# A change to a kernel

A Trainium2 kernel in Tile. Each change is traced through the code before it is run; then its result is given, and at the end why.

## The inputs

From the reference program:

~~~python
D_MODEL = 1024
BATCH = 1
SEQ = 256
DEPTH = 1
NSA_HEADS = 8
NSA_KV_GROUPS = 2
NSA_HEADS_PER_GROUP = NSA_HEADS // NSA_KV_GROUPS
NSA_HEAD_DIM = 64
CMP_BLOCK = 32
CMP_STRIDE = 16
CMP_RATIO = CMP_BLOCK // CMP_STRIDE
CMP_HIDDEN = 256
SLC_BLOCK = 64
SLC_TOPK = 16
WINDOW = 512
Q_BLOCK = 128
GLA_HEADS = 4
GLA_KEY_DIM = 64
GLA_VAL_DIM = 128
GLA_RANK = 16
GLA_TAU = 16.0
GLA_CHUNK = 64
MOE_GROUPS = 4
MOE_EXPERTS_PER_GROUP = 8
MOE_N_EXPERTS = MOE_GROUPS * MOE_EXPERTS_PER_GROUP
MOE_TOPK = 2
MOE_D_FF = 512
ROPE_THETA = 10000.0
EPS = 1e-6
NEG_INF = -1e30
FORCED_SCORE = 1e4
NSA_Q_W = NSA_HEADS * NSA_HEAD_DIM
NSA_KV_W = NSA_KV_GROUPS * NSA_HEAD_DIM
GLA_QK_W = GLA_HEADS * GLA_KEY_DIM
GLA_V_W = GLA_HEADS * GLA_VAL_DIM
IN_SPLITS = (NSA_Q_W,) + (NSA_KV_W,) * 6 + (3 * NSA_HEADS, GLA_QK_W, GLA_QK_W, GLA_V_W, GLA_RANK, GLA_V_W, D_MODEL, D_MODEL)
IN_WIDTH = sum(IN_SPLITS)
DEPTH_2 = 2
GRID_W = 64
CTX_LEN = 256
NORM_EPS = 1e-6
HEAD_DIM = 64
A_HEADS = 8
def setup_inputs(seed=0):
    out = dict(first_inputs(seed))
    for name, value in second_inputs(seed + 1).items():
        if name != "x":
            out[name + "_2"] = value
    return out
def setup_inputs(seed=0):
    import zlib
    import numpy as np
    out = dict(_drawn_inputs(seed))
    spreads = {}
    factors = {'cmp_pos_k': 8.0,
     'cmp_b1_k': 8.0,
     'cmp_b2_k': 8.0,
     'cmp_pos_v': 3.959,
     'cmp_b1_v': 8.0,
     'cmp_b2_v': 5.321,
     'gla_norm_g': 3.635,
     'b_grp': 3.368,
     'b_exp': 6.514,
     'g_final': 2.736,
     'ada_b_2': 7.038,
     'norm_g_2': 8.0,
     'a_sink_2': 8.0,
     'b_q_norm_g_2': 8.0,
     'b_w_uq_2': 4.258,
     'b_kv_norm_g_2': 8.0,
     'c_rpb_2': 8.0}
    for name, (base, spread) in spreads.items():
        noise = np.random.default_rng([zlib.crc32(name.encode()), seed]).standard_normal(out[name].shape)
        drawn = base * np.exp(spread * noise) if base else spread * noise
        out[name] = __import__('jax').numpy.asarray(drawn.astype(out[name].dtype))
    for name, factor in factors.items():
        out[name] = (out[name] * factor).astype(out[name].dtype)
    return out
~~~

## The kernel

This version passes the check below. Parts that the changes do not touch are left out, as marked.

~~~python
from contextlib import ExitStack
import numpy as np
import concourse.bass as bass
import concourse.tile as tile
from concourse import mybir
F32 = mybir.dt.float32
F32R = mybir.dt.float32r
I32 = mybir.dt.int32
AF = mybir.ActivationFunctionType
OP = mybir.AluOpType
AX = mybir.AxisListType
PSUM = bass.MemoryType.PSUM
DRAM = bass.MemoryType.DRAM
ENG = mybir.EngineType
D = 1024
KD = 8
# ... lines 17 to 51 left out
def _tables():
# ... lines 53 to 94 left out
    for k, a in t.items():
# ... lines 96 to 98 left out
        cols.append(a)
# ... lines 100 to 102 left out
VEC = {}
# ... lines 104 to 120 left out
def drive(*gens, back=None):
    live = [[i, 0.0, g] for i, g in enumerate(gens)]
    if back is not None and not back.over:
        live.append([-1, 0.0, back.gen])
    now, last = 0.0, {}
    while any(e[0] != -1 for e in live):
        CLOCK[0] = now
        for e in sorted(live, key=lambda e: (max(e[1] - now, 0.0), e[0])):
# ... lines 129 to 137 left out
            if isinstance(c, tuple) and hasattr(c[1], "__next__"):
                live.append([c[0], now, c[1]])
# ... lines 140 to 148 left out
class Feed:
    def __init__(self, net, specs, pool_every):
        self.net, self.specs, self.pool_every = net, specs, pool_every
        self.parts = []
        for c, (kd, _, _, subs) in enumerate(specs):
            for j, (n, pick) in enumerate(subs):
                m = max(1, PART // n)
                for k in range(0, kd, m):
                    end = k + m >= kd
                    self.parts.append((c, n, pick, k, min(m, kd - k), end, end and j == len(subs) - 1))
        self.raw, self.two = {}, {}
        self.loads = self.free = self.splits = self.at = 0
    def load(self, ahead=WS):
        while self.loads < len(self.specs) and self.loads < self.free + ahead:
            kd, n, load, _ = self.specs[self.loads]
# ... lines 164 to 188 left out
    def take(self):
        _, _, _, k, m, last, _ = self.parts[self.at]
# ... lines 191 to 221 left out
class Net:
    def __init__(self, ctx, tc, I, out, dbg=None):
        self.ctx, self.tc, self.I, self.out = ctx, tc, I, out
# ... lines 225 to 233 left out
    def t(self, pool, shape, tag, bufs=1, dt=F32):
        return pool.tile(shape, dt, name=tag, tag=tag, bufs=bufs)
    def bank(self, pool, tag, bufs):
        return pool.tile([128, 512], F32, name=tag, tag=tag, bufs=bufs)
    def dump(self, name, ap):
        if name in self.dbg:
            self.nc.gpsimd.dma_start(self.dbg[name], ap)
    def c(self, name):
        o, n = TAB_AT[name]
        return self.tab[:, o:o + n]
    def vcol(self, name, k=0, n=1):
        o, _ = VEC[name]
        return self.VT[:, o + k:o + k + n]
    def wait(self, *names):
        while not all(n in self.done for n in names):
            yield None
    def gmm(self, out, L, R, first, last):
        mm = self.nc.tensor.matmul
        if isinstance(L, tuple):
            ps = [(L[0], R[0]), (L[0], R[1]), (L[1], R[0])]
        else:
            ps = [(L, R)]
        for i, (l, r) in enumerate(ps):
            mm(out, l, r, start=first and i == 0, stop=last and i == len(ps) - 1, skip_group_check=True)
    def act(self, out, in_, f=AF.Copy, **kw):
        return self.nc.scalar.activation(out, in_, f, **kw)
    def tt(self, out, a, b, op):
        return self.nc.vector.tensor_tensor(out, a, b, op)
    def stt(self, out, a, s, b, op0, op1, **kw):
        return self.nc.vector.scalar_tensor_tensor(out, a, s, b, op0=op0, op1=op1, **kw)
    def ts(self, out, a, s1, s2=None, op0=OP.mult, op1=None):
        if op1 is None:
            return self.nc.vector.tensor_scalar(out, a, s1, None, op0=op0)
        return self.nc.vector.tensor_scalar(out, a, s1, s2, op0=op0, op1=op1)
    def copy(self, out, in_):
        return self.nc.vector.tensor_copy(out, in_)
    def split(self, hi, lo, src):
        self.act(hi, src)
        self.tt(lo, src, hi, OP.subtract)
    def newton(self, pool, ms, n, tag):
        y = self.t(pool, [128, n], tag + "y", 2)
        xh = self.t(pool, [128, n], tag + "x", 2)
        a = self.t(pool, [128, n], tag + "a", 2)
        self.ts(xh, ms, -0.5)
        self.ts(a.bitcast(I32), ms.bitcast(I32), 1, op0=OP.logical_shift_right)
        self.ts(y.bitcast(I32), a.bitcast(I32), -1.0, float(0x5F3759DF), OP.mult, OP.add)
        for _ in range(3):
            self.tt(a, y, y, OP.mult)
            self.tt(a, a, xh, OP.mult)
            self.stt(y, a, 1.5, y, OP.add, OP.mult)
        return y
    def rsqrt(self, pool, ss, n, inv_n, tag="rs"):
        ms = self.t(pool, [128, n], tag + "m", 2)
        for o, w, s in (inv_n if isinstance(inv_n, list) else [(0, n, inv_n)]):
            self.ts(ms[:, o:o + w], ss[:, o:o + w], s, EPS, OP.mult, OP.add)
        return self.newton(pool, ms, n, tag)
    def rms(self, pool, x, junk, tag):
        ss = self.t(pool, [128, 2], tag + "ss", 1)
        for i in range(2):
            self.act(junk[:, i], x[:, i], AF.Square, accum_out=ss[:, i:i + 1])
        return self.rsqrt(pool, ss, 2, 1.0 / D)
    def ws_tile(self):
        return self.ws.tile([128, CH], F32, name="wst", tag="wst", bufs=WS - 1)
    def w3_tile(self):
# ... lines 298 to 304 stand in the diff
            yield None
        self.we_at += 1
        return self.we_tile(ap, k, n), "we%d" % (self.we_at - 1)
    def we_tile(self, ap, k, n):
        v = self.we.tile([128, 2048], F32, name="we", tag="we", bufs=WE).rearrange("p (k n) -> p k n", k=k)
        self.nc.sync.dma_start(v, ap)
        return v
    def cols(self, w, c0, n, kd=KD):
        return kd, n, self.load_cols(w, c0, n), [(n, lambda v: v)]
    def load_cols(self, w, c0, n):
        return lambda v: self.nc.sync.dma_start(v, w[:, c0:c0 + n].rearrange("(k p) n -> p k n", p=128))
    def seg(self, R, a, b):
        return tuple(x[:, a:b] for x in R) if isinstance(R, tuple) else R[:, a:b]
    def setup(self):
        nc, I = self.nc, self.I
        st = self.ctx
        self.dram = self.pool(st, "dram", DRAM)
        P = self.pers
        self.tab = self.t(P, [128, TABLE.shape[1]], "tab")
        self.h = self.t(P, [128, 2, D], "h")
        self.VT = self.t(P, [128, 128], "VT")
        x = I["x"].rearrange("a (t p) d -> p (a t) d", p=128)
        nc.sync.dma_start(self.h[:, 0], x[:, 0])
        nc.scalar.dma_start(self.tab[:, :FIRST], I["table"][:, :FIRST])
        self.pos = self.t(P, [128, 2], "pos", dt=I32)
        nc.scalar.dma_start(self.pos, I["positions"].rearrange("a (t p) -> p (a t)", p=128))
        nc.sync.dma_start(self.h[:, 1], x[:, 1])
        self.ident = self.c("ident")
        self.mod = self.t(P, [128, 2, 24, 2], "mod")
        self.ssn = self.t(P, [128, 4, 2], "ssn")
        self.ss0 = self.t(P, [128, 2, 4], "ss0")
        self.ss1 = self.t(P, [128, 2, 4], "ss1")
        self.ss2 = self.t(P, [128, 2, 4], "ss2")
    def rows(self):
        nc, I = self.nc, self.I
        for n, (o, c) in VEC.items():
            if n == "g_mix":
                continue
            a = I[n]
            f = a.rearrange("(n p) -> n p", p=128) if len(a.shape) == 1 else \
                a.rearrange("a (n p) -> (a n) p", p=128)
            nc.sync.dma_start(self.vr[o:o + c], f)
        nc.sync.dma_start(self.tab[:, FIRST:], I["table"][:, FIRST:])
    def transposes(self, jobs, pool, tag, bufs):
        b = self.bank(pool, tag, bufs)
        for o, s in jobs:
            self.nc.tensor.transpose(b[:s.shape[1], o:o + 128], s, self.ident)
        return b
    def turn_h(self, k2, bufs):
        return self.transposes([(256 * j + 128 * i, self.h[:, i, (2 * k2 + j) * 128:(2 * k2 + j + 1) * 128])
                                for j in range(2) for i in range(2)], self.pm, "t", bufs)
    def turn_rows(self, pool, y, tag, bufs):
        n = y.shape[1]
        rb = self.t(pool, [128, n, 128], tag, 2)
        self.copy(rb, y[:, :, None].to_broadcast([128, n, 128]))
        b = self.transposes([(128 * i, rb[:, i]) for i in range(n)], self.pm, "t", bufs)
        R = self.t(pool, [128, 128 * n], tag, 2)
        self.act(R, b[:, 0:128 * n])
# ... lines 363 to 396 left out
    def mixer_in(self, A):
# ... lines 398 to 401 left out
        bs = [self.turn_h(k2, 5) for k2 in range(4)]
        xs = self.t(A, [128, 2, D], "mt1")
# ... lines 404 to 406 left out
        R = self.turn_rows(A, self.rsqrt(A, ss, 2, 1.0 / D), "r1rb", 5)
        hi = self.t(A, [128, KD, 256], "uhi", dt=F32R)
        lo = self.t(A, [128, KD, 256], "ulo", dt=F32R)
        for k in range(KD):
            t = xs[:, k // 4, 256 * (k % 4):256 * (k % 4) + 256]
            self.stt(t, bs[k // 2][:, 256 * (k % 2):256 * (k % 2) + 256], self.vcol("g_mix", k), R, OP.mult, OP.mult)
# ... lines 413 to 416 left out
    def rope_tables(self, A):
# ... lines 418 to 432 left out
        self.act(half, ang, AF.Sin, scale=0.5)
# ... lines 434 to 452 left out
    def proj_tok(self, U, n, kd=KD, need=None):
# ... lines 454 to 456 left out
        else:
            outs, same = [self.bank(self.pm, "m", 2)[:, :n] for _ in range(2)], False
        for k, w in self.feed.chunk():
            if need:
                yield from self.wait(need(k))
# ... lines 462 to 466 left out
    def proj_pair(self, U, place, after, need=None, hook=None):
        ws = self.feed.pair(*place)
        for i, c in ((0, 0), (0, 1), (1, 0), (1, 1)):
            b = self.bank(self.pm, "m", 2)[:, 0:256]
            for k in range(KD):
                if hook:
                    yield from hook(i, c, k)
                if need:
                    yield from self.wait(need(k))
# ... lines 476 to 478 left out
    def proj_feat(self, U, n=256, kd=KD, need=None):
        bs = [self.bank(self.pm, "m", 2) for _ in range(n // 256)]
        for k, w in self.feed.chunk():
            if need:
                yield from self.wait(need(k))
            for j in range(n // 128):
                self.gmm(bs[j // 2][:, 256 * (j % 2):256 * (j % 2) + 256], self.seg(w, 128 * j, 128 * j + 128),
                         tuple(u[:, k] for u in U), k == 0 and j % 2 == 0, k == kd - 1)
            yield 328 * (n // 128)
        self.res = bs
    def mixer_proj(self):
# ... lines 490 to 499 left out
        for ci in Z_ORDER:
            yield from self.proj_tok(self.uT, W_IN[ci][1])
            for i, ps in enumerate(self.res):
# ... lines 503 to 517 left out
                elif ci == 5:
                    self.act(self.gate[:, i], ps[:, 0:24], AF.Tanh, scale=0.5)
# ... lines 520 to 528 left out
                else:
                    o = self.sr[:, i, (ci - 9) * 256:(ci - 8) * 256]
                    th = self.t(A, [128, 256], "th", 1)
                    self.act(th, ps, AF.Tanh, scale=0.5)
# ... lines 533 to 535 left out
    def mixer_gates(self):
        self.mt = [self.t(self.A, [128, 2, D], "mt%d" % br) for br in range(2)]
        for br in (1, 0):
            for j in range(4):
                yield from self.proj_tok(self.uT, 256)
                for i, ps in enumerate(self.res):
                    self.act(self.mt[br][:, i, 256 * j:256 * j + 256], ps, AF.Tanh, scale=0.5)
# ... lines 543 to 548 left out
    def compress(self):
        nc, A, pm, I = self.nc, self.A, self.pm, self.I
        ident = self.ident
        T = self.t(A, [128, 2, D], "mt0").rearrange("p a d -> p (a d)")
# ... lines 553 to 567 left out
        yield from self.wait("z2")
# ... lines 569 to 582 left out
        for kv, n in enumerate("kv"):
            w1 = []
            for hf in range(2):
                w1.append((yield from self.we_load(I["cmp_w1_" + n][0][1024 * hf:1024 * hf + 1024]
# ... lines 587 to 608 left out
        self.act(tq, tq, AF.Tanh, scale=float(np.sqrt(2.0 / np.pi)))
# ... lines 610 to 636 left out
    def nsa_prep(self):
        nc, A, N, pm, I = self.nc, self.A, self.N, self.pm, self.I
# ... lines 639 to 674 left out
        for i in range(2):
# ... lines 676 to 696 left out
            if i:
                yield from self.wait(*["nsa%d0" % c for c in range(4)])
# ... lines 699 to 706 left out
    def nsa_unit(self, c, i):
        nc, N, pm = self.nc, self.N, self.pm
        yield from self.wait("prep")
# ... lines 710 to 721 left out
        bs = [self.bank(pm, "t", 5) for _ in range(nk)]
        for s in range(2):
            o = bs[s][:, :] if i else bs[0][:, 256 * s:256 * s + 256]
# ... lines 725 to 727 left out
        for n_, b in enumerate(bs):
# ... lines 729 to 753 left out
        yield from self.wait("cmp%d" % i)
# ... lines 755 to 768 left out
    def gla(self):
        nc, A, G, pm, I = self.nc, self.A, self.G, self.pm, self.I
# ... lines 771 to 783 left out
        yield from self.wait("z5", "z6", "z7", "z8")
# ... lines 785 to 800 left out
        EB, kT, kd4, S, prev = {}, {}, {}, {}, None
        for i in range(2):
# ... lines 803 to 812 left out
            self.act(en, b4[:, :, 1], AF.Exp, scale=-1.0)
# ... lines 814 to 870 left out
        yield from self.wait("z9", "z10")
# ... lines 872 to 874 left out
        for i in range(2):
            b = self.bank(pm, "t", 5)
            ob.append(b)
# ... lines 878 to 891 left out
        for i in range(2):
            for h in range(4):
                hs = slice(128 * h, 128 * h + 128)
                self.stt(og[:, i, hs], ob[i][:, hs], y[:, 4 * i + h:4 * i + h + 1], self.sr[:, i, hs],
# ... lines 896 to 901 left out
        for h2 in range(2):
            b = self.transposes([(256 * a + 128 * i, og[:, i, 128 * (2 * h2 + a):128 * (2 * h2 + a) + 128])
                                 for a in range(2) for i in range(2)], pm, "t", 5)
            for a in range(2):
                h = 2 * h2 + a
                s = b[:, 256 * a:256 * a + 256]
                self.act(self.gT[0][:, h], s, AF.Copy, scale=gn[:, h:h + 1])
# ... lines 909 to 912 left out
    def mixer_out(self):
        nc, A, pm, I = self.nc, self.A, self.pm, self.I
# ... lines 915 to 918 left out
        self.vc = self.t(self.P2, [128, 2, D], "vc")
        self.tiles, self.pre = self.expert_tiles(), []
        self.pre.append(next(self.tiles))
# ... lines 922 to 934 left out
        for half in range(2):
# ... lines 936 to 940 left out
            self.pre.append(next(self.tiles))
        for k2 in range(4):
            b = self.transposes([(256 * j + 128 * i, mix[:, i, (2 * k2 + j) * 128:(2 * k2 + j + 1) * 128])
                                 for j in range(2) for i in range(2)], pm, "t", 5)
            s = b.rearrange("p (k t) -> p k t", k=2)
            self.act(hi[:, 2 * k2:2 * k2 + 2], s, AF.Copy, scale=0.5)
            self.stt(lo[:, 2 * k2:2 * k2 + 2], s, 0.5, hi[:, 2 * k2:2 * k2 + 2], OP.mult, OP.subtract)
            yield 450
        hT = self.t(A, [128, KD, 256], "mt1")
        g = self.vcol("g_ffn", 0, 8)
        def turn(j):
            b = self.transposes([(256 * a + 128 * i, self.h[:, i, 256 * j + 128 * a:256 * j + 128 * a + 128])
                                 for a in range(2) for i in range(2)], pm, "t", 5)
            self.ts(hT[:, 2 * j + 1], b[:, 256:512], g[:, 2 * j + 1:2 * j + 2])
            self.act(hT[:, 2 * j], b[:, 0:256], AF.Copy, scale=g[:, 2 * j:2 * j + 1])
        def later(j):
            yield (0, 1500)
            turn(j)
            yield 450
        for j in range(4):
            self.pre.append(next(self.tiles))
            yield from self.proj_tok((hi, lo), 256)
            for i, ps in enumerate(self.res):
                o = self.h[:, i, 256 * j:256 * j + 256]
                self.tt(o, o, ps, OP.add)
                t = self.t(A, [128, 256], "th", 1)
                self.act(t, o, AF.Square, accum_out=self.ss0[:, i, j:j + 1])
            if j == 1:
                self.ctx_norm(self.vc, self.P2)
            if j < 3:
                yield (-2, later(j))
        b = self.bank(pm, "t", 5)
        def logits(k):
            for i in range(2):
                nc.tensor.matmul(b[:, 64 * i:64 * i + 36], hT[:, k, 128 * i:128 * i + 128], wr[:, k],
                                 start=k == 0 and i == 0, stop=k == KD - 1, skip_group_check=True)
        for k in range(4):
            logits(k)
        turn(3)
        self.y0 = self.rows_rsqrt(self.P2, self.ss0)
        for k in range(4, 8):
            logits(k)
        self.lg = self.t(self.P2, [128, 2, 36], "lg")
        for i in range(2):
            self.stt(self.lg[:, i], b[:, 64 * i:64 * i + 36], self.y0[:, i:i + 1], br, OP.mult, OP.add)
        yield 200
        self.sides = self.side_loads()
        self.side_q = [next(self.sides) for _ in range(WS - 1)]
        self.pre += [next(self.tiles) for _ in range(EARLY + WE - 6)]
        self.pre = self.pre[EARLY:] + self.pre[:EARLY]
        self.dump("h1", self.h)
        self.dump("lg", self.lg)
    def first_of(self, pool, eq, iota, shape, tag):
        n = shape[2]
        v = self.t(pool, shape, tag + "v")
        m = self.t(pool, [128, 2], tag + "m")
        io = iota[:, None, :].to_broadcast(shape)
        self.tt(v, eq, io, OP.mult)
        self.nc.vector.tensor_reduce(m, v, axis=AX.X, op=OP.min)
        self.tt(v, io, m[:, :, None].to_broadcast(shape), OP.is_equal)
        return v
# ... lines 1002 to 1010 stand in the diff
        mb = m[:, :, None].to_broadcast([128, 2, 4])
        ge = self.t(pool, [128, 2, 4], "ge")
        self.tt(ge, gl, mb, OP.is_equal)
        og = self.first_of(pool, ge, self.c("iota4"), [128, 2, 4], "fg")
        l4 = self.t(pool, [128, 2, 4, 8], "l4")
        self.tt(l4, el, og[:, :, :, None].to_broadcast([128, 2, 4, 8]), OP.mult)
        ing = self.t(pool, [128, 2, 8], "ing")
        nc.vector.reduce_sum(ing, l4.rearrange("p t g e -> p t e g"), axis=AX.X)
        m1 = self.t(pool, [128, 2], "m1")
        m2 = self.t(pool, [128, 2], "m2")
        eq = self.t(pool, [128, 2, 8], "eq")
        nc.vector.reduce_max(m1, ing, axis=AX.X)
        self.tt(eq, ing, m1[:, :, None].to_broadcast([128, 2, 8]), OP.is_equal)
        o1 = self.first_of(pool, eq, self.c("iota8"), [128, 2, 8], "f1")
        self.stt(ing, o1, -3e38, ing, OP.mult, OP.add)
        nc.vector.reduce_max(m2, ing, axis=AX.X)
        self.tt(eq, ing, m2[:, :, None].to_broadcast([128, 2, 8]), OP.is_equal)
        o2 = self.first_of(pool, eq, self.c("iota8"), [128, 2, 8], "f2")
        e = self.t(pool, [128, 2], "e2")
        self.tt(e, m2, m1, OP.subtract)
        self.act(e, e, AF.Exp)
        self.tt(ge, gl, mb, OP.subtract)
        self.act(ge, ge, AF.Exp)
        pg = self.t(pool, [128, 2], "pg")
        w1 = self.t(pool, [128, 2], "w1")
        sel = self.t(pool, [128, 2, 8], "sel8")
        cw = self.t(pool, [128, 2, 8], "cw8")
        self.tt(sel, o1, o2, OP.add)
        M = self.t(pool, [128, 2, 4, 8], "M32")
        self.C = C = self.t(self.B, [128, 2, 4, 8], "C32")
        ob = og[:, :, :, None].to_broadcast([128, 2, 4, 8])
        self.tt(M, sel[:, :, None, :].to_broadcast([128, 2, 4, 8]), ob, OP.mult)
        nc.vector.reduce_sum(pg, ge, axis=AX.X)
        self.stt(pg, e, 1.0, pg, OP.add, OP.mult)
        nc.vector.reciprocal(w1, pg)
        self.ts(w1, w1, 0.5)
        self.tt(e, e, w1, OP.mult)
        self.tt(o1, o1, w1[:, :, None].to_broadcast([128, 2, 8]), OP.mult)
        self.tt(o2, o2, e[:, :, None].to_broadcast([128, 2, 8]), OP.mult)
        self.tt(cw, o1, o2, OP.add)
        self.tt(C, cw[:, :, None, :].to_broadcast([128, 2, 4, 8]), ob, OP.mult)
        Mf = M.rearrange("p t g e -> p t (g e)")
        yield (0, ROUTE)
        b = self.bank(pt, "t", 2)
        nc.tensor.matmul(b[:, 0:32], self.c("before"), Mf[:, 0], start=True, stop=False, skip_group_check=True)
        nc.tensor.matmul(b[:, 32:64], self.c("before"), Mf[:, 1], start=False, stop=False, skip_group_check=True)
        nc.tensor.matmul(b[:, 32:64], self.c("ones"), Mf[:, 0], start=False, stop=True, skip_group_check=True)
        self.rk = self.t(self.B, [128, 2, 32], "rk")
        self.stt(self.rk, b[:, 0:64].rearrange("p (t e) -> p t e", t=2), 1.0, Mf, OP.add, OP.mult)
        self.Mf = Mf
        yield (400, 0)
    def fullest(self):
        b = self.bank(self.pt, "t", 2)
        for i in range(2):
            self.nc.tensor.matmul(b[:, 0:32], self.c("ones"), self.Mf[:, i], start=i == 0, stop=i == 1)
        cnt = self.t(self.B, [128, 1], "cnt")
        self.cnt = self.t(self.B, [128, 1], "cnti", dt=I32)
        self.nc.vector.reduce_max(cnt, b[:, 0:32], axis=AX.X)
        self.copy(self.cnt, cnt)
    def overflow(self):
        nc, tc, I = self.nc, self.tc, self.I
        most = nc.values_load(self.cnt[0:1, 0:1], min_val=0, max_val=256)
        with tc.If(most > 32):
            co = self.t(self.B, [128, 2, 32], "over")
            self.ts(co, self.rk, 32.5, op0=OP.is_ge)
            self.tt(co, co, self.C.rearrange("p t g e -> p t (g e)"), OP.mult)
            X, g = self.X, self.gp
            vT, hT = self.t(X, [128, KD, 256], "cqa"), self.t(X, [128, 4, 256], "cPT")
            t = self.t(X, [128, 2, D], "cxa")
            for i in range(2):
                self.ts(t[:, i], self.hs[:, i], self.y0[:, i:i + 1])
            for k2 in range(4):
                b = self.transposes([(256 * j + 128 * i, t[:, i, (2 * k2 + j) * 128:(2 * k2 + j + 1) * 128])
                                     for j in range(2) for i in range(2)], self.pt, "t", 2)
                self.tt(vT[:, 2 * k2:2 * k2 + 2], b.rearrange("p (k t) -> p k t", k=2),
                        g[:, 2 * k2:2 * k2 + 2, None].to_broadcast([128, 2, 256]), OP.mult)
            w = self.t(X, [128, 4, 512], "cxa")
            sc = self.dram.tile([32, 128, 2], F32, name="cover")
            for i in range(2):
                nc.sync.dma_start(sc.rearrange("e p t -> p t e")[:, i], co[:, i])
            with tc.For_i(0, 32, 1) as e:
                cw = self.t(self.B, [128, 2], "cwe")
                nc.sync.dma_start(cw, sc[bass.ds(e, 1)].rearrange("a p t -> p (a t)"))
                def load(ap, pairs=False):
                    if pairs:
                        nc.sync.dma_start(w.rearrange("p (j r) n -> p j (r n)", r=2),
                                          ap.rearrange("a (j p r) n -> p (a j) (r n)", p=128, r=2))
                    else:
                        nc.sync.dma_start(w, ap.rearrange("a (k p) n -> p (a k) n", p=128))
                    return w
                gu = []
                for n, tag in (("w_gate", "g"), ("w_up", "d")):
                    bs = [self.bank(self.pe, tag, 2) for _ in range(2)]
                    for hf in range(2):
                        v = load(I[n][0][bass.ds(e, 1), 512 * hf:512 * hf + 512], True)
                        for k in range(4):
                            for f in range(4):
                                nc.tensor.matmul(bs[f // 2][:, 256 * (f % 2):256 * (f % 2) + 256],
                                                 v[:, k, 128 * f:128 * f + 128], vT[:, 4 * hf + k],
                                                 start=hf == 0 and k == 0 and f % 2 == 0, stop=hf == 1 and k == 3,
                                                 skip_group_check=True)
                    gu.append(bs)
                for f2 in range(2):
                    o = hT[:, 2 * f2:2 * f2 + 2].rearrange("p f t -> p (f t)")
                    self.act(o, gu[0][f2], AF.Tanh, scale=0.5)
                    self.stt(o, o, 1.0, gu[0][f2], OP.add, OP.mult)
                    self.tt(o, o, gu[1][f2], OP.mult)
                for hf in range(2):
                    v = load(I["w_down"][0][bass.ds(e, 1), :, 512 * hf:512 * hf + 512])
                    for i in range(2):
                        b = self.bank(self.pt, "t", 2)
                        for k in range(4):
                            nc.tensor.matmul(b, hT[:, k, 128 * i:128 * i + 128], v[:, k], start=k == 0, stop=k == 3)
                        o = self.h[:, i, 512 * hf:512 * hf + 512]
                        self.stt(o, b, cw[:, i:i + 1], o, OP.mult, OP.add)
    def pairs(self, row):
        return row.rearrange("p (j c r) -> p j r c", j=4, r=2)
    def slots(self, q):
        nc, pt, B = self.nc, self.pt, self.B
        S = self.t(B, [128, 2, 4, 32], "S", 1)
        self.tt(S, self.c("iota1")[:, None, None, :].to_broadcast([128, 2, 4, 32]),
                self.rk[:, :, 4 * q:4 * q + 4, None].to_broadcast([128, 2, 4, 32]), OP.is_equal)
        W = self.t(B, [128, 2, 4, 32], "SW", 1)
        cv = self.C.rearrange("p t g e -> p t (g e)")[:, :, 4 * q:4 * q + 4, None]
        Sf = S.rearrange("p t e r -> p t (e r)")
        Wf = W.rearrange("p t e r -> p t (e r)")
# ... lines 1137 to 1142 stand in the diff
        w = self.t(B, [128, 1], "STw", 2)
        self.slot[q] = xg, (ST, w)
        g = self.gp
        for k4 in range(2):
            b = self.bank(pt, "t", 2)
            for k in range(4):
                for i in range(2):
                    kk = 4 * k4 + k
                    s = self.hs[:, i, 128 * kk:128 * kk + 128] if q else self.pairs(self.h[:, i])[:, kk // 2, kk % 2]
                    nc.tensor.matmul(b[:, 128 * k:128 * k + 128], s, Sy[:, i], start=i == 0, stop=i == 1)
            self.tt(xg[:, 4 * k4:4 * k4 + 4], b.rearrange("p (k s) -> p k s", k=4),
                    g[:, 4 * k4:4 * k4 + 4, None].to_broadcast([128, 4, 128]), OP.mult)
            self.done.add("slot%d%d" % (q, k4))
            yield (1800, 600)
            if not q and not k4:
                self.fullest()
                yield 400
        b = self.bank(pt, "t", 2)
        for i in range(2):
            nc.tensor.transpose(b[:, 128 * i:128 * i + 128], Wf[:, i], self.ident)
        self.act(self.t(B, [128, 256], "STj"), b[:, 0:256], AF.Copy, accum_out=w)
        self.ts(ST, b[:, 0:256], 0.0, op0=OP.is_gt)
        self.done.add("slot%d2" % q)
        yield 250
    def room(self):
        P = self.Q0
        yield self.t(self.P2, [128, 2048], "kTc")
        b = self.t(self.Qa, [128, 2, 2048], "kB")
        yield b[:, 0]
        yield b[:, 1]
        yield self.t(P, [128, 2048], "vB")
        yield self.t(self.Qa, [128, 2048], "kA")
        self.ring = ["we"] * WE + ["w3", "kTc"]
        n = 0
        while True:
            if n == WE + 1:
                self.ring.append(self.ring.pop(0))
            n += 1
            s = self.ring.pop(0)
            self.ring.append(s)
            if s == "we":
                yield self.we.tile([128, 2048], F32, name="we", tag="we", bufs=WE)
            elif s == "w3":
                yield self.w3_tile()[:, :2048]
            else:
                yield self.t(self.P2, [128, 2048], s)
    def expert_tiles(self):
        I, room = self.I, self.room()
        for q in range(8):
            es = [slice(4 * q + 2 * x, 4 * q + 2 * x + 2) for x in range(2)]
            aps = [I[n][0][s, 256 * j:256 * j + 256, :].rearrange("e (p r) n -> p e (r n)", r=2)
                   for n in ("w_gate", "w_up") for j in range(4) for s in es]
            if q < 7:
                aps += [I["w_down"][0][s, 128 * k:128 * k + 128, :].rearrange("e p n -> p e n") for k in range(4) for s in es]
            else:
                aps += [I["w_down"][0][28:32, 128 * k:128 * k + 128, 512 * hf:512 * hf + 512].rearrange("e p n -> p e n")
                        for hf in range(2) for k in range(4)]
            if not q:
                aps = aps[WE + 1:WE + 1 + EARLY] + aps[:WE + 1] + aps[WE + 1 + EARLY:]
            for ap in aps:
                v = next(room).rearrange("p (e n) -> p e n", e=ap.shape[1])
                self.nc.sync.dma_start(v, ap)
                yield v
    def expert_tile(self):
        n = len(self.used)
        if n >= EARLY + WE + 1:
            self.loaded = max(self.loaded, self.used[n - len(self.ring)] + DMA_LAT) + DMA_TILE
        v = self.pre.pop(0) if self.pre else next(self.tiles)
        late = max(0.0, self.loaded - CLOCK[0])
        self.used.append(max(self.loaded, CLOCK[0]) + 1100)
        return v, late
    def expert_pair(self):
        a, _ = self.expert_tile()
        b, late = self.expert_tile()
        return (a, b), late
    def experts(self):
        nc, B, pt = self.nc, self.B, self.pt
        self.used, self.loaded = [], 0.0
        yield from self.route()
# ... lines 1222 to 1230 stand in the diff
            xg, ST = self.slot.pop(q)
            bs = []
            for _ in range(2):
                b = self.bank(self.pe, "g", 2)
                for j in range(4):
                    if j == 2:
                        yield from self.wait("slot%d1" % q)
                    v, late = self.expert_pair()
                    yield (0, late)
                    for r in range(2):
                        for e in range(4):
                            nc.tensor.matmul(b[32 * e:32 * e + 32, :], xg[:, 2 * j + r, 32 * e:32 * e + 32],
# ... lines 1243 to 1248 stand in the diff
                if q < 7 and not bs:
                    yield (0.5, self.slots(q + 1))
                bs.append(b)
            th = self.t(B, [128, 512], "eth")
            self.act(th, bs[0], AF.Tanh, scale=0.5)
            self.stt(th, th, 1.0, bs[0], OP.add, OP.mult)
            self.tt(th, th, bs[1], OP.mult)
            yield from self.wait("slot%d2" % q)
            if q:
                yield from self.wait("back%d1" % (q - 1))
            yield (0, 1000)
            hT = self.t(B, [128, 4, 128], "hT", 1)
            b = self.transposes([(128 * k, th[:, 128 * k:128 * k + 128]) for k in range(4)], pt, "t", 2)
            self.act(hT, b.rearrange("p (k s) -> p k s", k=4))
            yield (450, 600)
            ds = [self.bank(self.pe, "d", 2) for _ in range(2)]
            for k in range(4 if q < 7 else 0):
                v, late = self.expert_pair()
                yield (0, late)
                for hf in range(2):
                    for e in range(4):
                        nc.tensor.matmul(ds[hf][32 * e:32 * e + 32, :], hT[:, k, 32 * e:32 * e + 32],
                                         v[e // 2][:, e % 2, 512 * hf:512 * hf + 512], start=k == 0, stop=k == 3)
                    yield 1000
            for hf in range(2):
                for k in range(4 if q == 7 else 0):
                    v, late = self.expert_tile()
                    yield (0, late)
                    for e in range(4):
                        nc.tensor.matmul(ds[hf][32 * e:32 * e + 32, :], hT[:, k, 32 * e:32 * e + 32], v[:, e],
                                         start=k == 0, stop=k == 3)
                    yield 1100
                    if q == 7 and hf and k == 3:
                        self.feed = Feed(self, self.x_specs(), POOL_C)
                        self.feed.load(WS - 1 if "c6" in self.done else 1)
                    if q == 7 and hf and k == 0:
                        yield from self.back_to_tokens(q, ST[0], ot, 0)
                        o = self.hs.rearrange("p t (a n) -> p (t a) n", a=2)
                        self.half_sums(0, [o[:, 0], o[:, 1]], [o[:, 2], o[:, 3]])
                ot = self.t(B, [128, 2, 512], "eo", dt=F32R)
                self.act(ot[:, 0], ds[hf], AF.Copy, scale=ST[1])
                self.stt(ot[:, 1], ds[hf], ST[1], ot[:, 0], OP.mult, OP.subtract)
                if q < 7:
                    yield (0.5, self.back_to_tokens(q, ST[0], ot, hf))
                elif hf:
                    yield from self.back_to_tokens(q, ST[0], ot, hf)
        o = self.hs.rearrange("p t (a n) -> p (t a) n", a=2)
        self.half_sums(1, [o[:, 0], o[:, 1]], [o[:, 2], o[:, 3]])
        self.done.add("experts")
        self.dump("h2", self.h)
    def back_to_tokens(self, q, ST, ot, hf):
        yield (0, 700)
        for i in range(2):
            b = self.bank(self.pt, "t", 2)
            for a in range(2):
                self.nc.tensor.matmul(b, ST[:, 128 * i:128 * i + 128], ot[:, a], start=a == 0, stop=a == 1)
            o = self.h[:, i, 512 * hf:512 * hf + 512]
            self.tt(o, o, b, OP.add)
# ... lines 1307 to 1309 left out
    def ada(self):
        nc, A = self.nc, self.A
        ahead = []
        def load():
            l, c, hf = todo.pop(0)
            ahead.append((yield from self.we_load(
# ... lines 1316 to 1327 left out
        for r, n in enumerate(("c_2", "c_ctx_2")):
            self.act(th[:, r], self.vcol(n, 0, 8), AF.Tanh, scale=0.5)
# ... lines 1330 to 1356 left out
    def gate_row(self, pool, l, r, tag, ps, pst, psb):
        g = self.t(pool, [128, D], tag)
# ... lines 1359 to 1377 left out
    def silu_to(self, out, ps, pool, shape):
        th = self.t(pool, shape, "sil", 1)
        self.act(th, ps, AF.Tanh, scale=0.5)
        self.stt(out, th, 1.0, ps, OP.add, OP.mult)
    def ctx_norm(self, hc, pool, xs=None):
# ... lines 1383 to 1392 left out
        y = self.rsqrt(pool, s2, 2, 1.0 / D, "rc")
        for i in range(2):
            self.ts((hc if xs is None else xs)[:, i], hc[:, i], y[:, i:i + 1])
    def ctx_uT(self, l, xs):
        ps = self.ps
        uT = self.t(self.X, [128, KD, 256], "cuT")
        for k2 in range(4):
            b = self.transposes([(256 * j + 128 * i, xs[:, i, (2 * k2 + j) * 128:(2 * k2 + j + 1) * 128])
                                 for j in range(2) for i in range(2)], ps, "s", 2)
            for j in range(2):
                k = 2 * k2 + j
                self.act(uT[:, k], b[:, 256 * j:256 * j + 256], AF.Identity,
                         scale=self.mod[:, l, 8 + k, 1:2], bias=self.mod[:, l, k, 1:2])
# ... lines 1406 to 1408 left out
        I = self.I
# ... lines 1410 to 1423 left out
    def side_next(self):
        v = self.side_q.pop(0)
        if len(self.side_q) < AHEAD_S:
            t = next(self.sides, None)
            if t is not None:
                self.side_q.append(t)
# ... lines 1430 to 1434 left out
    def ctx0(self):
        nc, X, ps, Q, I = self.nc, self.X, self.ps, self.Q0, self.I
        ident = self.ident
        yield from self.ctx_uT(0, self.vc)
        self.ring.append("vc")
# ... lines 1440 to 1442 left out
        for c0, n in CTX_AB:
# ... lines 1444 to 1457 left out
            if c0 == 1792:
                yield from self.wait("keep")
# ... lines 1460 to 1475 left out
        for k0 in (0, 2, 4):
# ... lines 1477 to 1479 left out
            for j in range(n):
                k = k0 + j
                g = self.vcol("b_q_norm_g_2", k) if k < 3 else self.vcol("b_kv_norm_g_2", k - 3)
                self.act(lT[:, k], b[:, 256 * j:256 * j + 256], AF.Copy, scale=g)
# ... lines 1484 to 1504 left out
        for c2 in range(2):
# ... lines 1506 to 1510 left out
            for s, (r, o) in enumerate(HALVES):
                hs = slice(4 * c2 + s, 4 * c2 + s + 3, 2)
                self.act(qa[r, hs], bv[r], AF.Copy, scale=0.125)
                self.stt(qa[o, hs], bv[r], 0.125, qa[r, hs], OP.mult, OP.subtract)
# ... lines 1515 to 1597 left out
        self.grow = [self.dram.tile([D], F32, name="grow%d" % l) for l in range(2)]
# ... lines 1599 to 1603 left out
        hc = self.t(X, [128, 2, D], "cuT")
# ... lines 1605 to 1636 left out
    def plain_softmax(self, pool, rows, n, scale, both=None, bufs=2):
# ... lines 1638 to 1645 left out
        if scale != 1.0:
            self.ts(nm, nm, scale)
        P = self.t(pool, [128, 2, n], "sP", bufs)
        for s in range(2):
            self.act(P[:, s], rows[s], AF.Exp, bias=nm[:, s:s + 1], scale=scale, accum_out=sm[:, s:s + 1])
# ... lines 1651 to 1656 left out
    def ctx1(self):
        nc, X, ps, I = self.nc, self.X, self.ps, self.I
        hc = self.hc1
        xs = self.t(X, [128, 2, D], "cxa")
# ... lines 1661 to 1664 left out
        for q in range(8):
            wk = self.side_next()
            if q == 7:
                self.done.add("c6")
                yield from self.wait("experts")
# ... lines 1670 to 1696 left out
        self.kB = self.t(self.Qa, [128, 8, 512], "kB")
# ... lines 1698 to 1711 left out
    def moe(self):
        with ExitStack() as st:
            self.B = self.pool(st, "B")
# ... lines 1715 to 1719 left out
            self.row = self.t(self.Q0, [128, D], "row")
            drive(self.experts(), self.side())
    def bcast_row(self, t, ap):
        self.nc.gpsimd.dma_start(t, bass.AP(tensor=ap.tensor, offset=ap.offset, ap=[[0, 128], [1, D]]))
        return t
    def x_uT(self, l, Y, bs, g, R, t0=0, n=256):
        hi, lo = self.uT
        tk = slice(t0, t0 + n)
        for k2 in range(4):
            tj = self.t(Y, [128, 2, 256], "fin", 2)
            for j in range(2):
                k = 2 * k2 + j
                t, B = tj[:, j, tk], self.mod[:, l, k, 0:1]
                self.stt(t, bs[k2][:, 256 * j + t0:256 * j + t0 + n], g[:, k:k + 1], R, OP.mult, OP.mult)
                if j:
                    self.act(t, t, AF.Identity, bias=B)
                    self.act(hi[:, k, tk], t)
                    (self.nc.vector if l else self.nc.gpsimd).tensor_tensor(lo[:, k, tk], t, hi[:, k, tk], OP.subtract)
                else:
                    self.act(hi[:, k, tk], t, AF.Identity, bias=B)
                    self.stt(lo[:, k, tk], t, B, hi[:, k, tk], OP.add, OP.subtract)
# ... lines 1741 to 1763 left out
    def x0_norms(self, Y):
# ... lines 1765 to 1768 left out
        self.ts(ms[:, 0:2], sm[:, 0:2], 1.0 / D, EPS, OP.mult, OP.add)
        self.ts(ms[:, 2:4], sm[:, 2:4], 1.0 / D)
# ... lines 1771 to 1774 left out
    def x_specs(self):
        nc, I = self.nc, self.I
        sp = []
        for name, c0, n in AB_X:
            if name == "uq0":
                sp.append((3, 768, self.load_cols(I["b_w_uq_2"][0], 0, 768),
                           [(384, lambda v: v[:, :, 0:384]), (384, lambda v: v[:, :, 384:768])]))
            elif name == "uk":
                sp.append((2, 1024, self.load_cols(I["b_w_ukv_2"][0], 0, 1024),
# ... lines 1784 to 1787 left out
            else:
                sp.append(self.cols(I["ab_in_w_2"][0], c0, n))
        sp += [self.cols(I["ab_out_w_2"][0], 256 * q, 256) for q in range(4)]
        for q, part in [(0, 2), (1, 2), (0, 1), (0, 0), (1, 1), (1, 0)] + [(q, part) for q in (2, 3) for part in (1, 0, 2)]:
            sp.append(self.cols(I["c_in_w_2"][0], 1024 * part + 256 * q, 256))
# ... lines 1793 to 1795 left out
    def x0_proj(self):
# ... lines 1797 to 1808 left out
        for name, _, n in AB_X:
# ... lines 1810 to 1812 left out
            if name[:2] == "uq":
                yield from self.wait("lT")
# ... lines 1815 to 1818 left out
                for i, ps in enumerate(self.res):
                    if hf:
                        yield from self.wait("qb0%d" % i)
# ... lines 1822 to 1848 left out
            for i, ps in enumerate(self.res):
# ... lines 1850 to 1870 left out
                else:
# ... lines 1872 to 1874 left out
                    yield from self.wait(("q0%d" if q else "ka%d") % i)
# ... lines 1876 to 1879 left out
                    self.act(hl[:, :, 0], t, scale=0.125)
# ... lines 1881 to 1885 left out
        yield from self.wait(*["s%d%d" % (c, i) for c in range(4, 8) for i in range(2)])
        self.ahead()
        gr = self.bcast_row(self.t(Y, [128, 8, 256], "xqb").rearrange("p a b -> p (a b)")[:, D:2 * D], self.grow[0])
# ... lines 1889 to 1920 left out
    def latents(self):
# ... lines 1922 to 1935 left out
        for ks in ((0, 1), (2, 3), (4,)):
            src = lambda k, i: (cq[:, i, 128 * k:128 * k + 128] if k < 3 else kv[:, i, 128 * (k - 3):128 * (k - 2)])
            b = self.transposes([(256 * j + 128 * i, src(k, i)) for j, k in enumerate(ks) for i in range(2)], pm, "t", 6)
            for j, k in enumerate(ks):
                g = self.vcol("b_q_norm_g_2", k) if k < 3 else self.vcol("b_kv_norm_g_2", k - 3)
                p = b[:, 256 * j:256 * j + 256]
                self.act(lT[0][:, k], p, AF.Copy, scale=g)
# ... lines 1943 to 1945 left out
    def z_chunk(self, q):
# ... lines 1947 to 1951 left out
        self.act(tf, ps, AF.Tanh, scale=0.5)
# ... lines 1953 to 1969 left out
    def finish(self, q, tags, *needs):
        yield from self.wait("g%d" % q, *["o%d%d" % (c, i) for c in (2 * q, 2 * q + 1) for i in range(2)], *needs)
# ... lines 1972 to 1974 left out
        self.act(self.oT[0][:, ks], self.oz[:, ks], AF.Copy, scale=0.5)
# ... lines 1976 to 1978 left out
    def unit(self, c, i, needs, scores, soft, vals):
        nc, Y, pm = self.nc, self.Y, self.pm
        mm = nc.tensor.matmul
        yield from self.wait(*needs)
        yield (0, max(0.0, max(self.done.at[n] for n in needs) + UNIT_Q - CLOCK[0]))
        yield ("unit", UNIT_GAP)
        rows = []
        for s in range(2):
            b = self.bank(pm, "t", 6)
            scores(b, s)
            rows.append(b)
# ... lines 1990 to 2036 left out
    def x_out(self, Y, gr, ss, first, done, hook=None):
# ... lines 2038 to 2053 left out
        for q in range(2):
            yield from self.wait("f0")
# ... lines 2056 to 2066 left out
        yield from self.proj_pair(self.oT, [self.t(Y, [128, KD, 256], tag, dt=F32R) for tag in ("xhi", "xlo")], after,
                                  hook=hook)
# ... lines 2069 to 2076 left out
    def rows_rsqrt(self, Y, ss):
        s2 = self.t(Y, [128, 2], "s2")
        self.nc.vector.reduce_sum(s2, ss, axis=AX.X)
        return self.rsqrt(Y, s2, 2, 1.0 / D)
    def row_rsqrt(self, Y, ss, i):
        s1 = self.t(Y, [128, 1], "s4", 2)
        self.nc.vector.reduce_sum(s1, ss[:, i, 0:3], axis=AX.X)
        self.ts(s1, s1, 1.0 / D, EPS, OP.mult, OP.add)
        ms = self.t(Y, [128, 1], "rs4m", 2)
        self.ts(ms, ss[:, i, 3:4], 1.0 / D, s1, OP.mult, OP.add)
        return self.newton(Y, ms, 1, "rs4")
    def x0(self):
        I = self.I
        with ExitStack() as st:
# ... lines 2091 to 2099 left out
            bs = [self.turn_h(k2, 6) for k2 in range(4)]
            self.x_u(Y)
            self.x_uT(0, Y, bs, self.gm, R)
# ... lines 2103 to 2126 left out
    def x1_proj(self, gr):
        nc, Y, pm, I = self.nc, self.Y, self.pm, self.I
        U = self.uT
        self.vl = self.t(Y, [128, 2, D], "vl")
# ... lines 2131 to 2148 left out
        yield from self.proj_pair(U, [self.t(Y, [128, KD, 256], "KS", 2, F32R) for _ in range(2)],
                                  lambda i, c, ps: keep(c, i, ps), hook=hook)
        for q in range(4):
            if q > 1:
                yield from self.wait(*["t%d%d" % (c, i) for c in (2 * q - 4, 2 * q - 3) for i in range(2)])
                self.bias(q)
            for part in (1, 0, 2) if q > 1 else (1, 0):
# ... lines 2156 to 2165 left out
                if part == 0:
                    qh = self.qh[q] = self.t(Y, [128, 4, 256], "QH", 2, F32R)
                    ql = self.ql[q % 2]
                    for s, (r, o) in enumerate(HALVES):
                        self.act(qh[r, s::2], bv[r], AF.Copy, scale=0.125)
                        if q < 2:
                            self.act(qh[o, s::2], bv[r], AF.Copy, scale=0.125)
# ... lines 2173 to 2186 left out
        yield from self.wait(*["t%d%d" % (c, i) for c in (6, 7) for i in range(2)])
        self.gf2 = self.bcast_row(self.t(self.Qa, [128, D], "kA"), I["final_g_2"])
# ... lines 2189 to 2195 left out
        yield from self.wait("f3")
# ... lines 2197 to 2216 left out
    def x1(self):
        I = self.I
        with ExitStack() as st:
# ... lines 2220 to 2225 left out
            gr = self.bcast_row(self.t(Y, [128, D], "row0"), self.grow[1])
# ... lines 2227 to 2229 left out
def build(tc, I, out, dbg=None, upto="all"):
# ... lines 2231 to 2234 left out
        n.ws = n.pool(ctx, "ws")
# ... lines 2236 to 2250 left out
_INS = [
    "x", "positions", "g_mix", "w_in", "cmp_pos_k", "cmp_w1_k", "cmp_b1_k", "cmp_w2_k", "cmp_b2_k", "cmp_pos_v",
    "cmp_w1_v", "cmp_b1_v", "cmp_w2_v", "cmp_b2_v", "gla_w_a2", "gla_b_a", "gla_norm_g", "w_proj_nsa",
    "w_proj_gla", "w_out", "g_ffn", "w_grp", "b_grp", "w_exp", "b_exp", "w_gate", "w_up", "w_down", "g_final", "c_2",
# ... lines 2255 to 2271 left out
~~~

## The check

Each version is built for the chip and then run in the instruction-level simulator with its race detector on. The run must end, and the outputs must be finite and agree with the reference within bounds. A version can fail by a data race, a semaphore race, a deadlock, NaN or inf, wrong values, a read of memory that it has not written, or a refusal by the build. The simulator fills memory that was never written with NaN and refuses most reads of bytes that still belong to an earlier tile. Tile gives a tile its slot at its first write; tiles of one tag take their slots in the order in which the code first writes them, while other ready work may be reordered; a deadlock over slots is found when the kernel is built.

## Change 1, to the kernel above

~~~diff
--- before.py
+++ after.py
@@ -298,7 +298,7 @@
         return self.ws.tile([128, CH], F32, name="w3", tag="w3")
     def side_tile(self, ap, k, n):
         v = self.ws_tile()[:, :k * n].rearrange("p (k n) -> p k n", k=k)
-        self.nc.sync.dma_start(v, ap)
+        self.nc.scalar.dma_start(v, ap)
         return v
     def we_load(self, ap, k, n):
         while self.we_at >= WE and "we%d" % (self.we_at - WE) not in self.done:
@@ -1002,9 +1002,6 @@
     def route(self):
         nc, pt = self.nc, self.pt
         pool, lg = self.B, self.lg
-        self.hs = self.t(pool, [128, 2, D], "hs")
-        for i in range(2):
-            nc.gpsimd.tensor_copy(self.hs[:, i].rearrange("p (j r c) -> p j r c", j=4, r=2), self.pairs(self.h[:, i]))
         gl, el = lg[:, :, 0:4], lg[:, :, 4:36].rearrange("p t (g e) -> p t g e", g=4)
         m = self.t(pool, [128, 2], "gm")
         nc.vector.reduce_max(m, gl, axis=AX.X)
@@ -1137,6 +1134,10 @@
         Sy = self.t(B, [128, 2, 128], "SY", 1)
         self.tt(Sy, Sf, self.y0[:, :, None].to_broadcast([128, 2, 128]), OP.mult)
         self.tt(W, S, cv.to_broadcast([128, 2, 4, 32]), OP.mult)
+        if not q:
+            self.hs = self.t(B, [128, 2, D], "hs")
+            for i in range(2):
+                nc.gpsimd.tensor_copy(self.hs[:, i].rearrange("p (j r c) -> p j r c", j=4, r=2), self.pairs(self.h[:, i]))
         yield (0, 1500 if q else SLOT)
         xg = self.t(B, [128, KD, 128], "xg", 2)
         ST = self.t(B, [128, 256], "ST", 2, F32R)
@@ -1222,9 +1223,6 @@
         self.slot = {}
         yield (-2, self.slots(0))
         for q in range(8):
-            if q == 0:
-                yield from self.wait("slot01")
-                self.overflow()
             if q == 1:
                 self.gf = self.bcast_row(self.row, self.I["g_final"])
             yield from self.wait("slot%d0" % q)
@@ -1243,6 +1241,9 @@
                                              v[e // 2][:, e % 2, 512 * r:512 * r + 512],
                                              start=j == 0 and r == 0, stop=j == 3 and r == 1)
                         yield 1000
+                    if not q and not bs and not j:
+                        yield from self.wait("slot01")
+                        self.overflow()
                     if not q and WE + 1 + EARLY == KD * len(bs) + 2 * j + 2:
                         self.keep()
                         self.done.add("keep")
~~~

### Trace

1. The diff, hunk by hunk.
 - Hunk 1, `side_tile`: the load into a `wst` tile (pool `ws`, `bufs=WS - 1`) is issued from `nc.scalar`, not `nc.sync`.
 - Hunk 2, `route`: drops the allocation of `self.hs` ([128, 2, 1024] F32, pool B, tag `hs`) and its two GpSimd copies.
 - Hunk 3, `slots`: puts the same allocation and copies after `W`, under `if not q`.
 - Hunk 4, `experts`: drops the `wait("slot01")` and `self.overflow()` that stood at the head of trip q=0.
 - Hunk 5, `experts`: puts that wait and call inside the j loop, under `not q and not bs and not j`. It touches pool `self.pe` tags `g` and `d` (2 banks each), pool `pt` tag `t`, and `self.h`.

2. Hunk 1. The call is a plain DMA from HBM to SBUF, no cast, no accumulate. The Trainium skill's DMA page lists plain transfers under SP/ACT, so the engine is legal. The question is whether an ACT queue entry that waits for a `wst` slot can hold up ACT work which the slot's release needs. The release comes from the readers of an older `wst` tile. `side_next` pops a tile and then traces one new load when fewer than `AHEAD_S` are queued, so which older tile's readers gate the load depends on `AHEAD_S` and the bodies of `side_loads` and `ctx0`, which are left out. The printed lines show no cycle here; this place stays open at low weight. Data ordering between the load and its readers is Tile's own dependency tracking, which does not depend on the issuing engine.

3. Hunks 2 and 3, who reads `self.hs`. Readers: `slots(q)` for q of 1 and up (`s = self.hs[:, i, ...] if q else self.pairs(self.h[:, i])...`), `overflow` (`self.ts(t[:, i], self.hs[:, i], ...)`) and the final sums in `experts`. The write is now in `slots(0)`, before its first `yield`.
 - `overflow` runs after `wait("slot01")`, which `slots(0)` adds at k4=1, later than the copy.
 - `slots(1)` is spawned by `yield (0.5, self.slots(q + 1))` after the first matrix of q=0, and j=2 of that matrix has passed `wait("slot01")`. The name is bound and the bytes written.

4. Does the later copy still take the unmodified `h`? The printed writers of `self.h` after `mixer_out` are `overflow` (`self.stt(o, b, cw[:, i:i + 1], o, ...)`) and `back_to_tokens`. Both come in code order after `slots(0)` passes the copy: `overflow` after `slot01`, `back_to_tokens(0, ...)` after the down products of q=0. Tile therefore orders the read of `h` ahead of those writes. GpSimd reads and writes SBUF only, as in the old lines, and `nc` is bound by `nc, pt, B = self.nc, self.pt, self.B`. Pool B holds the same tag at the same size, so space does not change. This place closes.

5. Hunk 4, waits that went with the removed block. `self.cnt`, read by `values_load`, is produced by `fullest()`, called in `slots(0)` after k4=0. `slot01` is added after k4=1, so the moved `wait("slot01")` still covers it. `wait("slot%d0" % q)` still precedes `xg, ST = self.slot.pop(q)`. The count and `rk` are both ready at the new place.

6. Hunk 5, first trip by hand. q=0, `bs = []`, first pass of `for _ in range(2)`: `b = self.bank(self.pe, "g", 2)`. Call this tile G0. At j=0 the loops over r and e emit matmuls into `b[32 * e:32 * e + 32, :]` with `start=j == 0 and r == 0`. The first write gives G0 one of the two `g` slots. After r=1 the new condition holds: q is 0, `bs` is empty (the append comes after the j loop), j is 0. So `self.overflow()` is traced here, with j=1, 2, 3 still to accumulate into G0 and `stop=j == 3 and r == 1` still ahead. After that G0 is read by `self.act(th, bs[0], AF.Tanh, scale=0.5)` and the `stt` that follows it.

7. What `overflow` asks of the same tag. Inside `tc.If` and `tc.For_i` it runs `bs = [self.bank(self.pe, tag, 2) for _ in range(2)]` for `("w_gate", "g")`. Call these tiles O0 and O1; pool and tag are those of G0, with `bufs` 2. The matmul at hf=0, k=0 writes f=0, 1 into `bs[0]` and f=2, 3 into `bs[1]`, so both are first-written early. Both are live together until `gu[0][f2]` is read for f2=0 and f2=1, after all the up products. The body needs two `g` slots at once.

8. Count of slots. Tag `g` has 2. G0 holds 1, O0 takes the other, and O1 has none. O0 and O1 need G0 to be released.
 - O0 is released after its last accessor, the `self.stt(o, o, 1.0, gu[0][f2], ...)` at f2=0. The gate matmuls f=2, 3 (into O1) come before it in code. Could the scheduler run O0's readers first and O1's writers after? O0 must be complete at hf=1, k=3. Each weight buffer `w` is one tile reused by `load`: the hf=1 load overwrites `w`, so it has to wait for all reads of hf=0, including the f=2, 3 matmuls into O1. O0's hf=1 part thus waits on O1's hf=0 writes, and O0 cannot be freed first.
 - G0 is released after its readers, which follow the matmuls of j=1, 2, 3, traced after the `If`.

9. Can the j=1..3 matmuls and the readers of G0 move ahead of the `If` block? The block is scheduled as a discrete unit, and nothing outside can be interleaved with it, so they would have to run wholly before it. Take the last G0 reader: `th` feeds `hT`, which feeds other products, but G0's own readers need only G0 and `bs[1]`. `self.tt(th, th, bs[1], OP.mult)` comes after them. By data alone the j=1..3 matmuls could go earlier. However, `build` runs the kernel under `tc.manual_schedule(engines={ENG.PE})`, so PE keeps its written order, and the `If`, whose body holds PE matmuls, keeps its place in it: the matmuls of j=1..3 stay behind the block. The loop inside it also carries the all-engine back edge. With later code held behind the block, G0's release follows the block, while the block's O1 needs that release.

10. Does the condition at run time spare it? `tc.If(most > 32)` decides only at run time. Slots are assigned when the kernel is built, whichever way the count falls, so O1's demand exists in every build.

11. Check against the old place. There the call stood before `b = self.bank(self.pe, "g", 2)` for q=0, so no `g` tile of `experts` was live, and O0 and O1 took both slots. Tag `d` remains free at the new place, since `ds` is allocated after the j loops; `t` tiles of `pt` have their readers traced before each suspension in the printed `slots`. Only `g` is short.

12. Remaining place: the loads in `overflow` write `self.X` tags `cqa`, `cPT` and `cxa`, and side work may have advanced further by the new point. The relevant parts of `ctx0` are left out, and this cannot be settled; it is also behind the slot shortage.

13. Weighing. The `hs` move closes by code order, and the queue change shows no printed cycle. The call into `overflow` in the middle of G0's accumulation demands a third `g` bank where two exist, with the only bank that could be freed waiting on matmuls after the block. That holds independently of data and is met at build. The forecast is a slot deadlock found when the kernel is built.

Verdict before the run: it deadlocks (chance of passing: 4 in 100).

### Result

The version deadlocked.

~~~text
DeadlockException: Deadlock detected!
Tile kB_3696 (needed by I-3697, InstMemset from kernel.py::1699) is waiting for a slot of tag 'kB' (without tag= or offset=, a tile's tag is its name) of pool 'Qa' (bufs=1); all of that tag's slots are held by kB_2827.
Tile w3_3749 (needed by I-3750, InstDMACopy from kernel.py::1205) is waiting for a slot of tag 'w3' (without tag= or offset=, a tile's tag is its name) of pool 'ws' (bufs=1); all of that tag's slots are held by w3_3324.
Tile kTc_3794 (needed by I-3795, InstDMACopy from kernel.py::1205) is waiting for a slot of tag 'kTc' (without tag= or offset=, a tile's tag is its name) of pool 'P2' (bufs=1); all of that tag's slots are held by kTc_2768.
Tile wst_3818 (needed by I-3819, InstDMACopy from kernel.py::301) is waiting for a slot of tag 'wst' (without tag= or offset=, a tile's tag is its name) of pool 'ws' (bufs=2); all of that tag's slots are held by wst_3316, wst_3318.
Tile cuT_5581 (needed by I-5582, InstDMACopy from kernel.py::1435) is waiting for a slot of tag 'cuT' (without tag= or offset=, a tile's tag is its name) of pool 'X' (bufs=1); all of that tag's slots are held by cuT_3399.
Tile vc_3853 (needed by I-3854, InstDMACopy from kernel.py::1205) is waiting for a slot of tag 'vc' (without tag= or offset=, a tile's tag is its name) of pool 'P2' (bufs=1); all of that tag's slots are held by vc_3751.
Tile SY_4022 (needed by I-4023, InstTensorTensor from kernel.py::261) is waiting for a slot of tag 'SY' (without tag= or offset=, a tile's tag is its name) of pool 'B' (bufs=1); all of that tag's slots are held by SY_3721.
Tile SW_4021 (needed by I-4024, InstTensorTensor from kernel.py::261) is waiting for a slot of tag 'SW' (without tag= or offset=, a tile's tag is its name) of pool 'B' (bufs=1); all of that tag's slots are held by SW_3720.
[cut]
~~~

## Trying a fix

Steps 7 to 10 found it: G0 plus O0 and O1 exceed `g`'s 2 slots. The printed lines, such as `kB_3696` and `SY_4022`, likely show work stuck behind the block; the message is cut before any `g` line. Reusing idle `d` keeps the moved call.

~~~diff
--- before.py
+++ after.py
@@ -1096,7 +1096,6 @@
                         nc.sync.dma_start(w, ap.rearrange("a (k p) n -> p (a k) n", p=128))
                     return w
-                gu = []
-                for n, tag in (("w_gate", "g"), ("w_up", "d")):
-                    bs = [self.bank(self.pe, tag, 2) for _ in range(2)]
+                for n in ("w_gate", "w_up"):
+                    bs = [self.bank(self.pe, "d", 2) for _ in range(2)]
                     for hf in range(2):
                         v = load(I[n][0][bass.ds(e, 1), 512 * hf:512 * hf + 512], True)
@@ -1107,10 +1106,11 @@
                                                  start=hf == 0 and k == 0 and f % 2 == 0, stop=hf == 1 and k == 3,
                                                  skip_group_check=True)
-                    gu.append(bs)
-                for f2 in range(2):
-                    o = hT[:, 2 * f2:2 * f2 + 2].rearrange("p f t -> p (f t)")
-                    self.act(o, gu[0][f2], AF.Tanh, scale=0.5)
-                    self.stt(o, o, 1.0, gu[0][f2], OP.add, OP.mult)
-                    self.tt(o, o, gu[1][f2], OP.mult)
+                    for f2 in range(2):
+                        o = hT[:, 2 * f2:2 * f2 + 2].rearrange("p f t -> p (f t)")
+                        if n == "w_gate":
+                            self.act(o, bs[f2], AF.Tanh, scale=0.5)
+                            self.stt(o, o, 1.0, bs[f2], OP.add, OP.mult)
+                        else:
+                            self.tt(o, o, bs[f2], OP.mult)
                 for hf in range(2):
                     v = load(I["w_down"][0][bass.ds(e, 1), :, 512 * hf:512 * hf + 512])
~~~

`overflow` now takes no `g` slot. Its gate banks hold both `d` slots, are read into `hT`, and then pass to the up banks; the values are the same, and no PSUM bank is added. `ds` comes later, so `d` is free. What remains is G0's accumulation held open across the `If`, and the `X` tags of step 12, on which side work may have a claim. Both look likely to hold, the `X` tags since `keep` is still marked after the call. Chance of passing: 77 in 100.

The patched version passed the check.

The run confirms that `overflow` can stand inside G0's accumulation once it takes no `g` slot; it was not run on a chip. The patch cures the fault for the check and keeps every hunk of the change. It adds an order: the up matmuls wait for the gate pair's readers to free `d`. The forecast's confidence about the `X` tags rested on left-out lines, and no run tested the `nc.scalar` load alone. The printed result does not show whether `most > 32` held in the run, so that the rewritten body gives the same values rests on the code.

## Why change 1 failed

The deciding rule is Tile's: tiles of one tag in one pool share `bufs` slots, and the `tc.If` body is scheduled as one unit, so code that is held behind the block, as the matmuls of j=1..3 are here by PE's written order under `tc.manual_schedule(engines={ENG.PE})`, cannot free a slot for it. Before the change, `overflow` was traced ahead of the first `g` bank of `experts`, so both slots were its own.

On a chip. The build stops while the instructions are being ordered, so no program exists and nothing reaches a chip.

The trace in hindsight. Steps 6 to 9 decided it. Step 9 has a false statement: "G0's own readers need only G0 and `bs[1]`". The `act` and the `stt` need only `bs[0]` and `th`; `bs[1]` enters at the later `self.tt(th, th, bs[1], OP.mult)`. The count is unaffected. Step 12 is also wrong to say that the loads in `overflow` write `cqa`, `cPT` and `cxa`: of these tags they write only `cxa`, through `w`, while `vT` (`cqa`) and `hT` (`cPT`) are written by compute instructions.

Steps 2 and 12 rested on left-out lines. The patched version keeps the `nc.scalar` load, the moved `hs` copy and the moved call, so the doubts about the ACT queue and the `X` tags were no fault in this check.

To carry over. When a `tc.If` block stands between the first write and the last use of a tile, in PSUM or in SBUF, and that last use is held behind the block, add for each tag of each pool the tiles live across the block to the others that the block must hold at once: a sum above `bufs` deadlocks.
